# A change to a kernel

A Trainium2 kernel in raw Bass. Each change is traced through the code before it is run; then its result is given, and at the end why.

## The inputs

From the reference program:

~~~python
D_MODEL = 1024
BATCH = 1
SEQ = 256
DEPTH = 1
DEC_BATCH = 8
DEC_SEQ = 1
PAST_LEN = 1024
PAGE_SIZE = 128
H_A = 8
DH_A = 64
Q_BLOCK = 128
FORGET_BIAS = 7.0
H_B = 4
DK_B = 64
DV_B = 128
GLA_RANK = 16
GLA_TAU = 16.0
GLA_CHUNK = 64
N_EXPERTS = 32
TOP_K = 4
D_FF = 1024
SWIGLU_LIMIT = 7.0
SWIGLU_ALPHA = 1.702
MOE_BLOCK = 128
RMS_EPS = 1e-6
W_A = H_A * DH_A
WK_B = H_B * DK_B
WV_B = H_B * DV_B
IN_SIZES = (W_A, W_A, W_A, H_A, WK_B, WK_B, WV_B, WV_B, GLA_RANK, D_MODEL, D_MODEL)
D_IN = sum(IN_SIZES)
kernel_name = "fox_gla_parallel_moe_adaln_step"
_drawn_inputs = setup_inputs
def setup_inputs(seed: int = 0) -> dict:
    key = jax.random.key(seed)
    ks = jax.random.split(key, 40)
    n_pages = PAST_LEN // PAGE_SIZE
    n_phys = (DEC_BATCH * n_pages * 5) // 4
    f32 = jnp.float32
    def nrm(k, shape, scale):
        return jax.random.normal(k, shape, f32) * scale
    L = DEPTH
    d = D_MODEL
    inputs = {
        "x_prompt": nrm(ks[0], (BATCH, SEQ, d), 1.0),
        "x_sample": nrm(ks[1], (DEC_BATCH, DEC_SEQ, d), 1.0),
        "c_prompt": nrm(ks[2], (BATCH, d), 1.0),
        "c_sample": nrm(ks[3], (DEC_BATCH, d), 1.0),
        "cache_k": nrm(ks[4], (L, n_phys, PAGE_SIZE, H_A, DH_A), 1.0),
        "cache_v": nrm(ks[5], (L, n_phys, PAGE_SIZE, H_A, DH_A), 1.0),
        "cache_logf": jax.nn.log_sigmoid(FORGET_BIAS + nrm(ks[6], (L, n_phys, PAGE_SIZE, H_A), 1.0)),
        "state_gla": nrm(ks[7], (L, DEC_BATCH, H_B, DK_B, DV_B), 0.5),
        "page_table": jax.random.permutation(ks[8], n_phys)[:DEC_BATCH * n_pages]
                          .reshape(DEC_BATCH, n_pages).astype(jnp.int32),
        "g_mix": 1.0 + nrm(ks[9], (L, d), 0.01),
        "g_ffn": 1.0 + nrm(ks[10], (L, d), 0.01),
        "g_final": 1.0 + nrm(ks[11], (d,), 0.01),
        "w_ada": nrm(ks[12], (L, d, 6 * d), 0.5 * d ** -0.5),
        "b_ada": nrm(ks[13], (L, 6 * d), 0.01),
        "w_in": nrm(ks[14], (L, d, D_IN), d ** -0.5),
        "b_f": FORGET_BIAS + nrm(ks[15], (L, H_A), 0.5),
        "w_alpha": nrm(ks[16], (L, GLA_RANK, WK_B), GLA_RANK ** -0.5),
        "b_alpha": nrm(ks[17], (L, WK_B), 0.5),
        "g_gla": 1.0 + nrm(ks[18], (L, WV_B), 0.01),
        "w_branch": nrm(ks[19], (L, W_A + WV_B, d), W_A ** -0.5),
        "w_o": nrm(ks[20], (L, d, d), d ** -0.5),
        "w_router": nrm(ks[21], (L, d, N_EXPERTS), d ** -0.5),
        "b_router": nrm(ks[22], (L, N_EXPERTS), 0.01),
        "w_gu": nrm(ks[23], (L, N_EXPERTS, d, 2 * D_FF), d ** -0.5),
        "b_gu": nrm(ks[24], (L, N_EXPERTS, 2 * D_FF), 0.01),
        "w_d": nrm(ks[25], (L, N_EXPERTS, D_FF, d), D_FF ** -0.5),
        "b_d": nrm(ks[26], (L, N_EXPERTS, d), 0.01),
    }
    return inputs
def setup_inputs(seed=0):
    import zlib
    import numpy as np
    out = dict(_drawn_inputs(seed))
    spreads = {}
    factors = {'cache_k': 6.706,
     'cache_v': 5.467,
     'cache_logf': 200.0,
     'g_mix': 3.969,
     'g_ffn': 13.88,
     'g_final': 187.055,
     'g_gla': 30.05,
     'b_router': 24.821,
     'b_gu': 100.561,
     'b_d': 200.0}
    for name, (base, spread) in spreads.items():
        noise = np.random.default_rng([zlib.crc32(name.encode()), seed]).standard_normal(out[name].shape)
        drawn = base * np.exp(spread * noise) if base else spread * noise
        out[name] = __import__('jax').numpy.asarray(drawn.astype(out[name].dtype))
    for name, factor in factors.items():
        out[name] = (out[name] * factor).astype(out[name].dtype)
    return out
~~~

## The kernel

This version passes the check below. Parts that the changes do not touch are left out, as marked.

~~~python
from contextlib import ExitStack
import concourse.bass as bass
import numpy as np
from concourse import mybir
F32 = mybir.dt.float32
I32 = mybir.dt.int32
U32 = mybir.dt.uint32
ALU = mybir.AluOpType
ACT = mybir.ActivationFunctionType
AX_X = mybir.AxisListType.X
P = 128
D = 1024
# ... lines 13 to 18 left out
HB, DK, DV = 4, 64, 128
CH = 64
NCH = TP // CH
PAGES, PAGE, N_PHYS = 8, 128, 80
NE, TOPK, FF = 32, 4, 1024
# ... lines 24 to 28 left out
EPS = 1e-6
LIMIT, ALPHA = 7.0, 1.702
SCALE = DH ** -0.5
TAU = 16.0
NEG = -1e30
EXP_CLAMP = 80.0
QA, KA, VA, FA = 0, 512, 1024, 1536
QB, KB, VB = 1544, 1800, 2056
RB, ALR, GA, GB = 2568, 3080, 3096, 4120
TOK_TILES = [(0, 128), (128, 128), (256, 8)]
RING = ("ada0:0 ada1:1 ada2:2 ada3:3 qa:4 ka:5 K0:0 va:1 K1:2 fqk:3 K2:4 K3:0 vb:5 K4:2 rb:1 K5:4 K6:3 ga0:0 K7:5 "
        "ga1:2 ada4:4 ada5:1 ada6:3 V0:0 V1:5 V2:4 V3:1 state:3 gb0:0 V4:5 V5:4 V6:1 V7:2 ada7:5 gb1:4 ada8:1 ada9:2 "
        "ada10:3 ada11:5 wb0:0 wb1:1 wo0:2 wo1:3")
ITEMS = [pair.split(":")[0] for pair in RING.split()]
SLOT_OF = {pair.split(":")[0]: int(pair.split(":")[1]) for pair in RING.split()}
WIN = {"qa": (QA, 512), "ka": (KA, 512), "va": (VA, 512), "fqk": (QB, 512), "vb": (VB, 512),
       "rb": (RB, 512), "ga0": (GA, 512), "ga1": (GA + 512, 512), "gb0": (GB, 512), "gb1": (GB + 512, 512)}
SLOTS = 6
SLOT = 512 * KT
# ... lines 48 to 53 stand in the diff
N_SMALL = 800
def decoder_step(nc, x_prompt, x_sample, c_prompt, c_sample, cache_k, cache_v, cache_logf, state_gla,
                 page_table, g_mix, g_ffn, g_final, w_ada, b_ada, w_in, b_f, w_alpha, b_alpha, g_gla,
                 w_branch, w_o, w_router, b_router, w_gu, b_gu, w_d, b_d,
                 y_prompt, y_sample, k_prompt, v_prompt, logf_prompt, gla_prompt,
                 k_sample, v_sample, logf_sample, gla_sample):
    with ExitStack() as ctx:
        def sb(name, shape, dt=F32):
            return ctx.enter_context(nc.sbuf_tensor(name, shape, dt))
        def sem(name):
            return ctx.enter_context(nc.semaphore(name))
        ps = ctx.enter_context(nc.psum_tensor("ps", [P, 8, 512], F32))
        ring = sb("ring", [P, SLOTS, SLOT])
        ident = sb("ident", [P, P])
        ones = sb("ones", [P, P])
        before = sb("before", [P, P])
        after = sb("after", [P, P])
        causal = sb("causal", [P, 2 * P])
        keep_s_le_t = sb("keep_s_le_t", [P, CH])
# ... lines 73 to 83 left out
        hT = sb("hT", [P, KT, T])
        tok = sb("tok", [P, 3, D])
        zone = sb("zone", [P, 10560])
        k_tok = sb("k_tok", [P, 3, WA])
        v_tok = sb("v_tok", [P, 2, WA])
        oT = sb("oT", [P, 4, T])
# ... lines 90 to 96 left out
        rows_512 = sb("rows_512", [P, 512])
        def part(base, rows, off, *dims):
            n = int(np.prod(dims))
            ap = base[rows, off:off + n]
            if len(dims) == 2:
                return ap.rearrange("p (a b) -> p a b", b=dims[1])
            if len(dims) == 3:
                return ap.rearrange("p (a b c) -> p a b c", b=dims[1], c=dims[2])
            return ap
        ALLP = slice(0, P)
        q_dram = nc.dram_tensor("q_dram", [NS, WA], F32).ap()
        vb_dram = nc.dram_tensor("vb_dram", [NS, HB * DV], F32).ap()
        qT = part(zone, ALLP, 0, 4, T)
        kT = part(zone, ALLP, 1056, 4, T)
        vT = part(zone, ALLP, 2112, 4, T)
        qbT = part(zone, ALLP, 3168, 2, T)
        kbT = part(zone, ALLP, 3696, 2, T)
        vbT = part(zone, ALLP, 4224, 4, T)
        rbT = part(zone, ALLP, 5280, 4, T)
        gaT = [k_tok[:, :, :].rearrange("p a b -> p (a b)")[:, m * T:(m + 1) * T] if m < 4 else part(zone, ALLP, 6336 + (m - 4) * T if m < 6 else 1056 + (m - 6) * T, T)
               for m in range(KT)]
        gbT = part(zone, ALLP, 8448, KT, T)
        past_lf = tok[:, 0, 0:512].rearrange("p (a j) -> p a j", j=PAGES)
        past_suffix = tok[:, 0, 512:1024].rearrange("p (a j) -> p a j", j=PAGES)
        vec_rows = part(zone, slice(0, N_VEC), 0, P)
        k_new_rows, v_new_rows = k_tok[0:NS, 2, :], k_tok[32:32 + NS, 2, :]
        al_x = part(zone, ALLP, 6336, 2, T)
        al_d = part(zone, ALLP, 6864, 2 * NCH, CH)
        al_b = part(zone, ALLP, 7376, 2 * NCH, CH)
        e_q = part(zone, ALLP, 7888, 2 * NCH, CH)
        e_k = part(zone, ALLP, 8400, 2 * NCH, CH)
        e_b = part(zone, ALLP, 8912, 2 * NCH, CH)
        q_rows = part(zone, slice(0, NS), 9936, WA)
        moving = part(zone, ALLP, 9424, HB, TP)
        attn_flat = attn[:, :, :].rearrange("p a b -> p (a b)")
        k_flat = k_tok[:, :, :].rearrange("p a b -> p (a b)")
        mod_rows = rows_512[:, :]
        q_first = tok[:, :, :].rearrange("p a (b c) -> p (a b) c", c=WA)
        q_last = oT[:, :, :].rearrange("p a b -> p (a b)")[:, 0:2 * WA].rearrange("p (b c) -> p b c", c=WA)
        fT = part(attn_flat, slice(0, HA), 384, T)
        f_nabs = part(attn_flat, slice(0, HA), 648, T)
        alrT = part(attn_flat, slice(32, 48), 912, T)
        masked = rows_512[:, :]
        kd_tok = tok[:, 0, 0:512].rearrange("p (i c k) -> p i c k", i=2, c=NCH)
        stack = tok[:, 1:3, :].rearrange("p a b -> p (a b)").rearrange("p (c h v) -> p c h v", c=NCH, h=HB)
        c_rows = hT[0:9, :, :].rearrange("p a b -> p (a b)")[:, 0:D]
        junk = hT[:, :, :].rearrange("p a b -> p (a b)")[:, D + 64:2 * D + 64]
        rstd_diag = attn[:, 0, :].rearrange("p (t c) -> p t c", t=3)
        al_nabs = part(zone, ALLP, 8400, 2, T)
        ob_sq = part(zone, ALLP, 2112, 4, T)
        ob_rs = ob_sq
        obT = part(zone, ALLP, 0, 4, T)
        vb_rows = rows_512[0:NS, :]
        lf_rows = gla_S[0:NS * PAGES, :, :, :].rearrange("p a b c -> p (a b c)")
        acc = part(zone, ALLP, 0, KT, T)
        xg = part(zone, ALLP, 2112, KT, 4, CAP)
        gate_hid = part(zone, ALLP, 4160, 2 * FF)
        gate_v = part(zone, ALLP, 4160, FF)
        hid = part(zone, ALLP, 5184, FF)
        b_gu_rows = part(zone, ALLP, 6208, 2 * FF)
        pick = part(zone, ALLP, 8256, 2, 4, PCAP)
        put = part(zone, ALLP, 8704, 3, 4, CAP)
        putT = part(zone, ALLP, 9472, 2, T)
        place = part(zone, ALLP, 10000, 3, NE)
        gates = part(zone, ALLP, 10096, 3, NE)
        w_r = part(attn_flat, ALLP, 0, KT, NE)
        b_d_sb = k_flat[0:NE, 0:D]
        gatesT = k_flat[0:NE, D:D + T]
        logitsT = gatesT
        sq_zone = part(zone, ALLP, 0, KT, T)
# ... lines 167 to 174 stand in the diff
            off = at[0]
            at[0] += int(np.prod(dims))
            assert at[0] <= N_SMALL, at[0]
            return part(small, slice(0, rows), off, *dims)
        ssq = tiny(P, 3)
        rstd = tiny(P, 3)
        row_max = tiny(P, 16)
        row_sum = tiny(P, 16)
        row_inv = tiny(P, 16)
        b_last = tiny(P, 2 * NCH)
        la_new = tiny(P, 2, NS)
        qb_new = tiny(P, 2, NS, 2)
        qk_new = tiny(P, HA, NS)
        s_new = tiny(P, HA, NS)
        f_diag = tiny(NS, HA, NS)
        f_new = tiny(P, HA, NS)
        dec_max = tiny(P, HA * NS)
        dec_top = tiny(P, HA * NS)
        dec_diag = tiny(HA * NS, HA * NS)
# ... lines 194 to 198 left out
        logits = part(attn_flat, ALLP, 1024, 3, NE)
        rest = part(attn_flat, ALLP, 1120, 3, NE)
        chosen = part(attn_flat, ALLP, 1216, 3, NE)
        top8 = part(attn_flat, ALLP, 1312, 3, 8)
        keys8 = part(attn_flat, ALLP, 1336, 3, 8)
        xs_gain = part(attn_flat, ALLP, 256, KT, NS)
        b_r = part(attn_flat, ALLP, 320, NE)
        wr_gain = part(attn_flat, ALLP, 648, KT, NE)
        logit_bias = part(attn_flat, ALLP, 904, 3, NE)
        sq_sum = part(zone, ALLP, 2112, T)
# ... lines 209 to 211 left out
        row_t = attn_flat[:, 384:384 + T]
        landed = [sem(f"landed{s}") for s in range(SLOTS)]
# ... lines 214 to 218 left out
        named = {}
        def sig(name):
            if name not in named:
                named[name] = sem("s_" + name)
            return named[name]
        v_index, a_index, q_index = {}, {}, {}
        freed = {}
        slot_count = [0] * SLOTS
        landing = {}
        for item in ITEMS:
            s = SLOT_OF[item]
            slot_count[s] += 16 * (PAGES // 2 if item[0] in "KV" else 1)
            landing[item] = (s, slot_count[s])
        def slot_before(item):
            n = ITEMS.index(item)
            earlier = [other for other in ITEMS[:n] if SLOT_OF[other] == SLOT_OF[item]]
            return earlier[-1] if earlier else None
        def slot_ap(item):
            return ring[:, landing[item][0], :]
# ... lines 238 to 248 stand in the diff
            i = int(item[1:])
            return (i, n) if item[0] == "K" else (4 * (i // 4) + n % 4, 2 * (i % 4) + n // 4)
        def load_pages(eng, item, half, done, slot_free):
            slot = landing[item][0]
            rows = (cache_k if item[0] == "K" else cache_v)[0].rearrange("n s h d -> n s (h d)")
            order = range(half * PAGES // 2, (half + 1) * PAGES // 2)
            at_ = [b * PAGES + j for b, j in (page_of(item, n) for n in order)]
            pages = [eng.value_load(pages_row[0:1, a:a + 1], min_val=0, max_val=N_PHYS - 1) for a in at_]
            eng.wait_ge(*slot_free)
            for j, page in zip(order, pages):
                eng.dma_start(ring[:, slot, j * WA:(j + 1) * WA],
                              rows[bass.ds(page, 1), :, :].rearrange("a s c -> (a s) c")).then_inc(done, 16)
        block = ctx.enter_context(nc.Block())
        @block.tensor
        def _(pe):
            def vector_bank(ahead=0):
                n = len(v_index) + ahead
                if n >= 3:
                    pe.wait_ge(vector_free, n - 2)
# ... lines 268 to 302 left out
            for k in range(KT):
                bank = vector_bank()
                for t, (t0, tn) in enumerate(TOK_TILES):
                    ins = transpose(bank[:, t0:t0 + tn], tok[0:tn, t, k * P:(k + 1) * P])
                vector_filled(ins, f"xT{k}")
            def modulate(first, bank, n_parts):
                for n in n_parts:
                    item = f"ada{first + n}"
                    arrived(pe, item)
                    w = slot_ap(item)[:, 0:4096].rearrange("p (k c) -> p k c", k=2)
                    for kk in range(2):
                        for q in range(4):
                            ins = pe.matmul(bank[32 * q:32 * q + 32, :], cT[:, 2 * n + kk, :],
                                            w[:, kk, q * 512:(q + 1) * 512], start=(n == 0 and kk == 0),
                                            stop=(n == 3 and kk == 1), skip_group_check=True)
                    if n < 3:
                        release(ins, item)
                    else:
                        ins.then_inc(sig(f"mod{first // 4}_full"), 1)
                        freed[item] = (sig(f"mod{first // 4}_full"), 1)
# ... lines 323 to 338 left out
            def project(item, col, width, name, last=False, free=True):
                w = slot_ap(item)[:, 0:WIN[item][1] * KT].rearrange("p (k c) -> p k c", k=KT)
                c0 = col - WIN[item][0]
                bank = scalar_bank()
                for k in range(KT):
                    if name == "q0":
                        pe.wait_ge(sig("h_even" if k % 2 == 0 else "h_odd"), k // 2 + 1)
                    ins = pe.matmul(bank[0:width, 0:T], w[:, k, c0:c0 + width], hT[:, k, :],
                                    start=(k == 0), stop=(k == KT - 1))
                scalar_filled(ins, name)
                if last and free:
                    freed[item] = (scalar_full, len(a_index))
            def tiles(item, first, name, numbers, free=True):
                for i in numbers:
                    project(item, WIN[item][0] + first + i * P, P, f"{name}{i}",
                            last=(first + (i + 1) * P == WIN[item][1]), free=free)
# ... lines 355 to 376 left out
            for k in range(KT):
                pe.matmul(bank[0:HA, 0:T], w_f[:, k, :], hT[:, k, :], start=(k == 0), stop=(k == KT - 1),
                          skip_group_check=True)
                ins = pe.matmul(bank[32:48, 0:T], w_alr[:, k, :], hT[:, k, :], start=(k == 0), stop=(k == KT - 1),
# ... lines 381 to 449 left out
            def pair_scores(i):
                banks = [vector_bank(), vector_bank(ahead=1)]
                last = [None, None]
                for t in range(2):
                    c0, n = (0, P) if t == 0 else (P, 2 * P)
                    for f in range(2):
                        half = slice(64 * f, 64 * f + 64)
                        pe.matmul(banks[f][:, c0:c0 + n], qT[half, i, t * P:(t + 1) * P], kT[half, i, 0:n],
                                  start=True, stop=False)
                    for f in range(2):
                        half, row = slice(64 * f, 64 * f + 64), 64 * f + 2 * i + f
                        last[f] = pe.matmul(banks[f][:, c0:c0 + n], ident[half, row:row + 1].to_broadcast([64, P]),
                                            neg_cum[half, 0:n], start=False, stop=True)
                for f in range(2):
                    vector_filled(last[f], f"scores{2 * i + f}")
# ... lines 465 to 487 left out
            def gate_tile():
# ... lines 489 to 491 left out
                project(item, WIN[item][0] + m * P, P, f"{item}_{m}", last=(m == 3))
# ... lines 493 to 543 left out
            for c2 in range(2):
                bank = scalar_bank()
                for c in (2 * c2, 2 * c2 + 1):
                    for h in range(HB):
                        i, other = h // 2, 64 - 64 * (h % 2)
                        c0 = (c % 2) * 256 + i * DV
                        ins = pe.matmul(bank[other:other + 64, c0:c0 + DV], vbT[:, h, c * CH:(c + 1) * CH],
# ... lines 551 to 554 left out
            for i in range(2):
                banks, last = [vector_bank(), vector_bank(ahead=1)], [None, None]
                for c in range(NCH):
                    for f in range(2):
                        half, other = slice(64 * f, 64 * f + 64), slice(64 - 64 * f, 128 - 64 * f)
                        last[f] = pe.matmul(banks[f][other, c * CH:(c + 1) * CH], e_k[half, i * NCH + c, :],
                                            e_q[half, i * NCH + c, :], start=True, stop=True)
                for f in range(2):
                    vector_filled(last[f], f"A{i}{f}")
            pe.wait_ge(sig("kd"), 1)
            banks, last = [scalar_bank(), scalar_bank(ahead=1)], [None, None]
            for i in range(2):
                for c in range(NCH):
                    for f in range(2):
                        half, other = slice(64 * f, 64 * f + 64), slice(64 - 64 * f, 128 - 64 * f)
                        c0 = (i * NCH + c) * 64
                        last[f] = pe.matmul(banks[f][other, c0:c0 + 64], al_d[half, i * NCH + c, :],
                                            ident[half, 64 * f:64 * f + 64], start=True, stop=True)
            for f in range(2):
                scalar_filled(last[f], f"kd_tok{f}")
# ... lines 575 to 577 left out
            for i in range(2):
                banks, last = [vector_bank(), vector_bank(ahead=1)], [None, None]
                for c in range(NCH):
                    for f in range(2):
                        half, other = slice(64 * f, 64 * f + 64), slice(64 - 64 * f, 128 - 64 * f)
                        last[f] = pe.matmul(banks[f][half, c * DV:(c + 1) * DV], kd_tok[other, i, c, :],
                                            stack[other, c, 2 * i + f, :], start=True, stop=True)
                for f in range(2):
                    vector_filled(last[f], f"kv{i}{f}")
            for i in range(4, NS):
                cached_values(i)
            def gla_output(h):
                other = slice(64 - 64 * (h % 2), 128 - 64 * (h % 2))
                bank = vector_bank()
                for c in range(NCH):
                    rows = other if c == 0 else ALLP
                    ins = pe.matmul(bank[:, c * CH:(c + 1) * CH], stack[rows, c, h, :],
                                    moving[rows, h, c * CH:(c + 1) * CH], start=True, stop=True)
# ... lines 596 to 630 left out
            pe.wait_ge(sig("oT"), 1)
            wb = [slot_ap(f"wb{n}")[:, 0:4096].rearrange("p (k c) -> p k c", k=4) for n in range(2)]
            for m in range(KT):
                for n, src in enumerate((oT[:, :, :], obT)):
                    if m == 0 and n == 1:
                        pe.wait_ge(sig("gla_done"), 1)
# ... lines 637 to 669 left out
            def token_squares(sq, last):
                for t, (t0, tn) in enumerate(TOK_TILES):
                    pe.matmul(ps[0:tn, 5, 96 + t:97 + t], sq[:, t0:t0 + tn], ones[:, 0:1],
                              start=False, stop=last, skip_group_check=True)
                return pe.matmul(ps[:, 5, 99:99 + NS], ones[:, :], sq[:, TP:T],
                                 start=False, stop=last, skip_group_check=True)
            for m in range(KT):
                bank = vector_bank()
                for k in range(KT):
                    ins = pe.matmul(bank[:, 0:T], wo[k // 4][:, k % 4, m * P:(m + 1) * P], hT[:, k, :],
# ... lines 680 to 689 left out
            token_squares(sq_zone[:, KT - 1, :], True).then_inc(sig("x1_sums"), 1)
# ... lines 691 to 737 left out
            def gather(q, cold):
                pe.wait_ge(sig("pick_ready"), q + 1)
                for i in range(KT // 2):
                    if i >= 2:
                        pe.wait_ge(sig("read"), q * 10 + (i - 1))
                    elif not cold:
                        pe.wait_ge(sig("read"), q * 10 + (i - 1))
                    bank = ps[:, 6 + i % 2, :]
                    for kk in range(2):
                        k = 2 * i + kk
                        for t in range(2):
                            ins = pe.matmul(bank[:, kk * 4 * PCAP:(kk + 1) * 4 * PCAP], tok[:, t, k * P:(k + 1) * P],
# ... lines 750 to 752 left out
            def gather_half(par):
                if par == 0:
                    pe.wait_ge(sig("pick_ready"), 1)
                for i in range(2):
                    if par:
                        pe.wait_ge(sig("read"), 1 + i)
                    bank = ps[:, 6 + i, :]
                    for kk in range(4):
                        k = 4 * i + kk
                        for t in range(2):
                            ins = pe.matmul(bank[:, kk * 2 * PCAP:(kk + 1) * 2 * PCAP], tok[:, t, k * P:(k + 1) * P],
                                            pick[:, t, 2 * par:2 * par + 2, :].rearrange("p e s -> p (e s)"),
                                            start=(t == 0), stop=(t == 1))
                    ins.then_inc(sig("filled"), 1)
            def expert_slot(kind, i, n, edge):
                _, slot, value = expert_load(kind, i, n, edge)
                pe.wait_ge(landed[slot], value)
                return ring[:, slot, :]
            def gate_up(q, par, edge, cold, half_by_half=False):
                n = q * 2 + par
                if not cold:
                    if par == 0:
                        pe.wait_ge(sig("rows_ready"), q + 1)
# ... lines 776 to 785 stand in the diff
                        pe.wait_ge(sig("read"), 1 + s // 2 + 2 * par)
                    elif par == 0:
                        pe.wait_ge(sig("read"), q * 10 + (s + 1))
                    for kk in range(2):
# ... lines 790 to 802 stand in the diff
                    if par == 0 or first:
                        pe.wait_ge(sig("read"), q * 10 + (3 + 2 * par + g))
                    if par == 1:
                        pe.wait_ge(sig("added"), q * KT + (7 + g))
                    for k in range(4):
                        ins = transpose(ps[:, 6 + g, k * P:(k + 1) * P], hid[:, (4 * g + k) * P:(4 * g + k + 1) * P])
                    ins.then_inc(sig("filled"), 1)
            def turn_put(q):
                pe.wait_ge(sig("put_ready"), q + 1)
                for par in range(2):
                    pe.wait_ge(sig("read"), q * 10 + (7 + par))
                    for t, (t0, tn) in enumerate(TOK_TILES):
                        ins = transpose(ps[:, 6 + par, t0:t0 + tn],
                                        put[0:tn, t, 2 * par:2 * par + 2, :].rearrange("p e s -> p (e s)"))
                    ins.then_inc(sig("filled"), 1)
            def down(q, par, edge, cold):
                n = q * 2 + par
                if not cold:
                    pe.wait_ge(sig("ye_ready"), n)
                for s in range(2):
                    pe.wait_ge(sig("read"), q * 10 + (5 + 2 * par + s))
                    w = [expert_slot("dn", 2 * s + j, n, edge)[:, 0:4096].rearrange("p (k c) -> p k c", k=4)
                         for j in range(2)]
                    for kk in range(4):
                        k = 4 * s + kk
                        for c in range(2):
                            for j in range(2):
                                ins = pe.matmul(ps[64 * j:64 * j + CAP, 4 + c, :], hidT[:, k, j * CAP:(j + 1) * CAP],
                                                w[j][:, kk, c * 512:(c + 1) * 512],
                                                start=(k == 0), stop=(k == KT - 1), skip_group_check=True)
                                if kk == 3 and c == 1:
                                    ins.then_inc(sig("slots_used"), 1)
            def combine(q, last):
                pe.wait_ge(sig("ye_ready"), q * 2 + 2)
                pe.wait_ge(sig("read"), q * 10 + 10)
                for m in range(KT):
                    if m >= 2:
                        pe.wait_ge(sig("added"), q * KT + (KT + m - 1))
                    elif not last:
                        pe.wait_ge(sig("read"), q * 10 + (15 + m))
                    for par in range(2):
                        ins = pe.matmul(ps[:, 6 + m % 2, 0:T], ye_tok[par][:, m * P:(m + 1) * P], putT[:, par, :],
                                        start=(par == 0), stop=(par == 1))
                    ins.then_inc(sig("summed"), 1)
            def quad(q, first, last, cold):
                gate_up(q, 0, first, cold)
                if first:
                    if cold:
                        gather_half(1)
                        turn_gates()
                    gate_up(q, 1, False, False, cold)
                    turn_hidden(q, 0, cold, first)
                    if cold:
                        output_bias()
                else:
                    down(q - 1, 1, False, False)
                    turn_hidden(q, 0, cold, first)
                    combine(q - 1, False)
                    gate_up(q, 1, False, False)
                down(q, 0, False, cold)
                turn_hidden(q, 1, cold, first and not cold)
                turn_put(q)
                if not last:
                    gather(q + 1, False)
            def one_round(rnd):
                q = rnd * QUADS
                cold = isinstance(rnd, int)
                if not cold:
                    pe.wait_ge(sig("added"), q * KT + KT)
                if cold:
# ... lines 873 to 875 left out
                quad(q, True, False, cold)
# ... lines 877 to 889 left out
            for g in range(2):
                pe.wait_ge(sig("yT"), 4 * g + 4)
                for t, (t0, tn) in enumerate(TOK_TILES):
                    bank = scalar_bank()
                    for k in range(4):
                        ins = transpose(bank[0:tn, k * P:(k + 1) * P], hT[:, 4 * g + k, t0:t0 + tn])
                    scalar_filled(ins, f"y_tok{t}{g}")
        @block.scalar
        def _(act):
# ... lines 899 to 915 left out
            def copy_out(dst, name, rows=P, cols=T, func=ACT.Copy, scale=1.0):
                bank = take(name)
                src = bank[0:rows, 0:cols]
# ... lines 919 to 930 left out
            for t, (t0, tn) in enumerate(TOK_TILES):
                if t:
                    act.wait_ge(sig("ssq"), t)
                nc.scalar.activation(junk[0:tn, :], tok[0:tn, t, :], ACT.Square,
# ... lines 935 to 944 left out
            for k in range(1, KT, 2):
                nc.scalar.activation(hT[:, k, 0:TP], hT[:, k, 0:TP], ACT.Identity, bias=modT[:, k, 0:1],
# ... lines 947 to 960 left out
            def token_rows(name, t):
                dst = k_tok if name == "k" else v_tok
                out = dst[:, t, :] if t < 2 else k_new_rows if name == "k" else v_new_rows
                copy_out(out, f"{name}_tok{t}", rows=TOK_TILES[t][1], cols=512)
# ... lines 965 to 1026 left out
            for off in (6336, 1056):
                late = part(zone, ALLP, off, 2 * T)
# ... lines 1029 to 1056 left out
            for n in range(4):
                t, g = n // 2, n % 2
                act.wait_ge(sig("h2_full"), n + 1)
                nc.scalar.activation(tok[:, t, g * 512:(g + 1) * 512], ps[:, H2_BANKS[n], :], ACT.Copy,
# ... lines 1061 to 1063 left out
            def take_gathered(q):
                for i in range(KT // 2):
                    act.wait_ge(sig("filled"), q * 10 + (i + 1))
                    for kk in range(2):
                        k = 2 * i + kk
                        ins = nc.scalar.activation(
                            xg[:, k, :, 0:PCAP],
                            ps[:, 6 + i % 2, kk * 4 * PCAP:(kk + 1) * 4 * PCAP].rearrange("p (e s) -> p e s", s=PCAP),
                            ACT.Identity, bias=modT[:, 24 + k, 0:1], scale=gain2[:, k, 0:1])
                    ins.then_inc(sig("read"), 1)
            def take_half(par):
                for i in range(2):
                    act.wait_ge(sig("filled"), 2 * par + i + 1)
                    for kk in range(4):
                        k = 4 * i + kk
                        ins = nc.scalar.activation(
                            xg[:, k, 2 * par:2 * par + 2, 0:PCAP],
                            ps[:, 6 + i, kk * 2 * PCAP:(kk + 1) * 2 * PCAP].rearrange("p (e s) -> p e s", s=PCAP),
# ... lines 1082 to 1095 left out
            def take_output(q, par, last):
                act.wait_ge(sig("slots_used"), down_done(q * 2 + par, last))
                for c in range(2):
                    ins = nc.scalar.activation(ye_tok[par][:, c * 512:(c + 1) * 512], ps[:, 4 + c, :], ACT.Copy)
                ins.then_inc(sig("ye_ready"), 1)
            def quad(q, first, last):
                sigmoid(q, 0)
                if not first:
# ... lines 1104 to 1109 left out
                if not last:
                    take_gathered(q + 1)
            def one_round(rnd):
                q = rnd * QUADS
                if isinstance(rnd, int):
# ... lines 1115 to 1123 left out
            act.wait_ge(sig("gla_stored"), 32)
# ... lines 1125 to 1134 left out
            for g in range(2):
                for t, (t0, tn) in enumerate(TOK_TILES):
                    copy_out(tok[0:tn, t, g * 512:(g + 1) * 512], f"y_tok{t}{g}", rows=tn, cols=512)
        @block.vector
        def _(dve):
# ... lines 1140 to 1181 left out
            for k in range(KT):
                ins = V.tensor_tensor(hT[:, k, :], xT[:, k, :], take("rstd")[:, 0:T], ALU.mult)
# ... lines 1184 to 1188 left out
            chain(V.tensor_tensor(hT[:, :, TP:T], hT[:, :, TP:T], gain1[:, :, 1:9], ALU.mult))
            chain(V.tensor_tensor(hT[:, :, TP:T], hT[:, :, TP:T], modT[:, 0:KT, 1:9], ALU.add))
            for k in range(0, KT, 2):
                V.tensor_scalar(hT[:, k, 0:TP], hT[:, k, 0:TP], gain1[:, k, 0:1], modT[:, k, 0:1], ALU.mult,
# ... lines 1193 to 1367 left out
            for s in range(10):
# ... lines 1369 to 1393 left out
                if s % 2 == 1 and s >= 3:
                    i = (s - 3) // 2
                    give(V.tensor_copy(oT[:, i, 0:TP], take(f"o{i}")[:, 0:TP]), f"o{i}")
# ... lines 1397 to 1449 left out
            for f in range(2):
                half = slice(64 * f, 64 * f + 64)
                ins = V.tensor_tensor(oT[half, :, TP:T], o_new[half, :, :], inv4[half, :, f, :], ALU.mult)
            ins.then_inc(sig("oT"), 1)
# ... lines 1454 to 1466 left out
            ins.then_inc(sig("gla_done"), 1)
            modulation(1)
            dve.wait_ge(scalar_free, a_index["gb1_3"])
            for m in range(KT):
                give(V.tensor_tensor(hT[:, m, :], take(f"y0_{m}")[:, 0:T], gaT[m], ALU.mult), f"y0_{m}")
                give(V.tensor_tensor(gbT[:, m, :], take(f"y1_{m}")[:, 0:T], gbT[:, m, :], ALU.mult), f"y1_{m}",
                     then_read=True)
                ins = V.tensor_tensor(hT[:, m, :], hT[:, m, :], gbT[:, m, :], ALU.add)
# ... lines 1475 to 1512 left out
            dve.wait_ge(sig("x1_sums"), 1)
# ... lines 1514 to 1541 left out
            chain(V.tensor_reduce(rounds_f[:, 0:1], bank[:, 3 * NE:4 * NE], AX_X, ALU.max))
            for t in range(2):
                ins = V.scalar_tensor_tensor(out=place[:, t, :], in0=bank[:, t * NE:(t + 1) * NE], scalar=1.0,
                                             in1=chosen[:, t, :], op0=ALU.add, op1=ALU.mult)
            chain(ins)
            chain(V.tensor_scalar(place[:, 0:2, :], place[:, 0:2, :], -1.0, None, ALU.add))
            def set_pick(q):
                for t in range(2):
                    ins = V.tensor_tensor(pick[:, t, :, :], slots_iota[:, :].unsqueeze(1).to_broadcast([P, 4, PCAP]),
                                          place[:, t, bass.ds(q * 4, 4)].unsqueeze(2).to_broadcast([P, 4, PCAP]),
                                          ALU.is_equal)
                ins.then_inc(sig("pick_ready"), 1)
            def set_put(q, qq):
                dve.wait_ge(sig("filled"), q * 10 + 4)
                dve.wait_ge(sig("pick_ready"), q + 1)
                for t in range(2):
                    V.tensor_tensor(put[:, t, :, 0:PCAP], pick[:, t, :, :],
                                    gates[:, t, bass.ds(qq * 4, 4)].unsqueeze(2).to_broadcast([P, 4, PCAP]), ALU.mult)
                V.tensor_tensor(put[0:NS, 2, :, PCAP:CAP], ident[0:NS, 0:NS].unsqueeze(1).to_broadcast([NS, 4, NS]),
                                gates[0:NS, 2, bass.ds(qq * 4, 4)].unsqueeze(2).to_broadcast([NS, 4, NS]), ALU.mult)\
# ... lines 1562 to 1567 stand in the diff
                if after_turn is not None:
                    dve.wait_ge(sig("filled"), after_turn)
                V.tensor_scalar(hid, ps[:, 2:4, :].rearrange("p a b -> p (a b)"),
                                LIMIT, -LIMIT, ALU.min, ALU.max).then_inc(sig("up_clipped"), 1)
                dve.wait_ge(sig("up_clipped"), n + 1)
                V.scalar_tensor_tensor(out=hid, in0=hid, scalar=1.0, in1=gate_v, op0=ALU.add, op1=ALU.mult)\
                    .then_inc(sig("up_times_gate"), 1)
                dve.wait_ge(sig("up_times_gate"), n + 1)
                dve.wait_ge(sig("sig_ready"), n + 1)
                V.tensor_tensor(hid, hid, sig_v, ALU.mult).then_inc(sig("hid_ready"), 1)
            def add_quad(q):
                for m in range(KT):
                    dve.wait_ge(sig("summed"), q * KT + (KT + m + 1))
                    V.tensor_tensor(acc[:, m, :], acc[:, m, :], ps[:, 6 + m % 2, 0:T], ALU.add)\
                        .then_inc(sig("added"), 1)
            def quad(q, qq, first, last, cold):
                swiglu(q, 0, first)
                set_put(q, qq)
                if first:
# ... lines 1587 to 1589 left out
                if not last:
                    set_pick(qq + 1)
                if cold:
                    output_bias()
                swiglu(q, 1, False, q * 10 + 6 if first else None)
                if not last:
                    set_rows(qq + 1)
            def one_round(rnd):
                q = rnd * QUADS
                cold = isinstance(rnd, int)
                if not cold:
# ... lines 1601 to 1605 left out
                if cold:
# ... lines 1607 to 1610 left out
                quad(q, 0, True, False, cold)
# ... lines 1612 to 1651 left out
            for k in range(KT):
                V.scalar_tensor_tensor(out=hT[:, k, :], in0=xT[:, k, :], scalar=vec["g_final"][:, k:k + 1],
                                       in1=row_t, op0=ALU.mult, op1=ALU.mult).then_inc(sig("yT"), 1)
        @block.sync
        def _(sp):
# ... lines 1657 to 1659 left out
            def load(item):
                earlier = slot_before(item)
                if item[0] not in "KV" and earlier is not None:
                    sp.wait_ge(*freed[earlier])
                    if earlier == "state":
                        sp.wait_ge(sig("state_stored"), 16)
                s, _ = landing[item]
                dst = ring[:, s, :]
                if item[0:3] == "ada":
                    a = int(item[3:])
                    part_no, kp = a // 4, a % 4
                    sp.dma_start(dst[:, 0:4096].rearrange("p (k c) -> p k c", k=2),
                                 w_ada[0].rearrange("(k p) c -> p k c", p=P)[
                                     :, 2 * kp:2 * kp + 2, part_no * 2048:(part_no + 1) * 2048])\
                        .then_inc(landed[s], 16)
                elif item == "qa":
                    for c, done in ((0, landed[s]), (256, sig("qa_second"))):
                        sp.dma_start(dst[:, 0:512 * KT].rearrange("p (k c) -> p k c", k=KT)[:, :, c:c + 256],
                                     w_in[0].rearrange("(k p) c -> p k c", p=P)[:, :, QA + c:QA + c + 256])\
                            .then_inc(done, 16)
                elif item in WIN:
                    c0, n_cols = WIN[item]
                    sp.dma_start(dst[:, 0:n_cols * KT].rearrange("p (k c) -> p k c", k=KT),
                                 w_in[0].rearrange("(k p) c -> p k c", p=P)[:, :, c0:c0 + n_cols])\
                        .then_inc(landed[s], 16)
                elif item[0] in "KV":
                    b = int(item[1:])
                    if not loaded_pages[0]:
                        sp.wait_ge(sig("pages"), 32)
                        loaded_pages[0] = True
                    load_pages(sp, item, 0, landed[s], freed[earlier])
                elif item == "state":
                    sp.dma_start(dst[:, 0:NS * 2 * DV].rearrange("p (a v) -> p a v", v=DV),
                                 state_gla[0].rearrange("b (i f) k v -> (f k) (b i) v", f=2))\
                        .then_inc(landed[s], 16)
                else:
                    w = w_branch if item[1] == "b" else w_o
                    r = int(item[2:])
                    sp.dma_start(dst[:, 0:4096].rearrange("p (k c) -> p k c", k=4),
                                 w[0].rearrange("(k p) c -> p k c", p=P)[:, 4 * r:4 * r + 4, :])\
                        .then_inc(landed[s], 16)
            def store(dst, src):
                sp.dma_start(dst, src).then_inc(sig("stored_early"), 16)
            for item in ITEMS:
                load(item)
                if item == "ada0":
                    sp.dma_start(tok[:, 0:2, :], x_prompt[0].rearrange("(t p) d -> p t d", p=P))\
                        .then_inc(sig("x_tok"), 16)
                    sp.dma_start(tok[0:NS, 2, :], x_sample.rearrange("b s d -> (b s) d"))\
                        .then_inc(sig("x_tok"), 16)
                if item == "K0":
                    w_in_rows = w_in[0].rearrange("(k p) c -> p k c", p=P)
                    for col, n, at in ((FA, HA, 0), (ALR, 16, HA * KT)):
                        sp.dma_start(thin[:, at:at + KT * n].rearrange("p (k c) -> p k c", k=KT),
                                     w_in_rows[:, :, col:col + n]).then_inc(sig("thin_columns"), 16)
                if item == "ga0":
                    sp.wait_ge(vector_free, v_index["f_tok"])
                    sp.wait_ge(scalar_free, a_index["v_tok2"])
                    for src, new, d_p, d_s in ((k_tok, k_new_rows, k_prompt, k_sample),
                                               (v_tok, v_new_rows, v_prompt, v_sample)):
                        store(d_p[0, 0].rearrange("(t p) h d -> p t (h d)", p=P), src[:, 0:2, :])
                        store(d_s[0].rearrange("b s h d -> (b s) (h d)"), new)
                    store(logf_prompt[0, 0].rearrange("(t p) h -> p t h", p=P), f_tok[:, 0:2, :])
# ... lines 1723 to 1740 stand in the diff
                        sp.wait_ge(sig("slots_used"), number + (1 - SLOTS))
                    s, e = i // 2, pair * 2 + i % 2
                    if kind == "gu":
                        src, k = gu[bass.ds(e, 1), :, 2 * s:2 * s + 2, :], 2
                    else:
                        src, k = dn[bass.ds(e, 1), :, 4 * s:4 * s + 4, :], 4
                    sp.dma_start(ring[:, slot, 0:4096].rearrange("p (k c) -> p k c", k=k),
                                 src.rearrange("e p k c -> (e p) k c")).then_inc(landed[slot], 16)
# ... lines 1749 to 1755 stand in the diff
                    load_expert("dn", n + p, p, False)
                load_expert("dn", n + (PAIRS - 1), PAIRS - 1, True)
            load_round(0)
            sp.wait_ge(sig("rounds"), 1)
            rounds = sp.value_load(rounds_i[0:1, 0:1], min_val=1, max_val=MAX_ROUNDS)
            with sp.If(rounds > 1):
                with sp.Fori(1, rounds) as rnd:
                    load_round(rnd)
            for g in range(2):
                cols = slice(g * 512, (g + 1) * 512)
                sp.wait_ge(scalar_free, a_index[f"y_tok1{g}"])
                sp.dma_start(y_prompt[0].rearrange("(t p) d -> p t d", p=P)[:, :, cols], tok[:, 0:2, cols])\
                    .then_inc(sig("stored"), 16)
                sp.wait_ge(scalar_free, a_index[f"y_tok2{g}"])
                sp.dma_start(y_sample.rearrange("b s d -> (b s) d")[:, cols], tok[0:NS, 2, cols])\
                    .then_inc(sig("stored"), 16)
            sp.wait_ge(sig("stored_early"), 16 * 6)
            sp.wait_ge(sig("stored"), 64)
        @block.gpsimd
        def _(pool):
# ... lines 1776 to 1829 left out
            for i in range(2):
                nc.gpsimd.dma_start(gla_prompt[0, 0, 2 * i:2 * i + 2].rearrange("f k v -> (f k) v"),
                                    gla_S[:, NCH - 1, i, :]).then_inc(sig("gla_stored"), 16)
# ... lines 1833 to 1840 left out
            pool.wait_ge(sig("gla_stored"), 32)
            pool.wait_ge(sig("state_stored"), 16)
_INS = ["x_prompt", "x_sample", "c_prompt", "c_sample", "cache_k", "cache_v", "cache_logf", "state_gla",
        "page_table", "g_mix", "g_ffn", "g_final", "w_ada", "b_ada", "w_in", "b_f", "w_alpha", "b_alpha",
        "g_gla", "w_branch", "w_o", "w_router", "b_router", "w_gu", "b_gu", "w_d", "b_d"]
_OUTS = [(1, TP, D), (NS, 1, D), (1, 1, TP, HA, DH), (1, 1, TP, HA, DH), (1, 1, TP, HA), (1, 1, HB, DK, DV),
         (1, NS, 1, HA, DH), (1, NS, 1, HA, DH), (1, NS, 1, HA), (1, NS, HB, DK, DV)]
def kernel(**inputs):
# ... lines 1849 to 1852 left out
    for name in _INS:
        a = np.ascontiguousarray(inputs[name])
        arrays[f"in_{name}"] = a
        args.append(nc.dram_tensor(f"in_{name}", a.shape, mybir.dt.from_np(a.dtype), kind="ExternalInput").ap())
    for i, shape in enumerate(_OUTS):
        args.append(nc.dram_tensor(f"out_{i}", shape, F32, kind="ExternalOutput").ap())
# ... lines 1859 to 1861 left out
~~~

## The check

Each version is built for the chip and then run in the instruction-level simulator with its race detector on. The run must end, and the outputs must be finite and agree with the reference within bounds. A version can fail by a data race, a semaphore race, a deadlock, NaN or inf, wrong values, a read of memory that it has not written, or a refusal by the build. The simulator fills memory that was never written with NaN and refuses most reads of bytes that still belong to an earlier tile.

## Change 1, to the kernel above

~~~diff
--- before.py
+++ after.py
@@ -48,6 +48,7 @@
 H2_BANKS = (0, 1, 6, 7)
 LAST = ["gb1", "ada11", "wb0", "wb1", "wo0", "wo1"]
 EXPERT_SLOTS = [SLOT_OF[item] for item in LAST]
+SPARES = 2
 VEC_ROWS = {"b_ada": (0, 48), "g_mix": (48, 8), "g_ffn": (56, 8), "g_final": (64, 8), "g_gla": (72, 4),
             "b_alpha": (76, 2)}
 N_VEC = 78
@@ -167,8 +168,17 @@
         hidT = oT[:, :, :].rearrange("p a b -> p (a b)")[:, 0:KT * P].rearrange("p (k c) -> p k c", c=P)
         sig_v = attn_flat[:, 0:FF]
         ye_tok = [v_tok[:, :, :].rearrange("p a b -> p (a b)"), gla_S[:, :, :, :].rearrange("p a b c -> p (a b c)")]
-        spare = [[gate_hid[:, c * 512:(c + 1) * 512] for c in range(4)],
-                 [ye_tok[c // 2][:, (c % 2) * 512:(c % 2 + 1) * 512] for c in range(4)]]
+        hT_flat = hT[:, :, :].rearrange("p a b -> p (a b)")
+        oT_flat = oT[:, :, :].rearrange("p a b -> p (a b)")
+        put_512 = part(zone, ALLP, 8704, 512)
+        spare = {6: [[(gate_hid, 0, 2 * FF)], [(ye_tok[0], 0, FF), (ye_tok[1], FF, FF)]],
+                 7: [[(hT_flat, 0, 2 * FF)], [(zone, 0, 2 * FF)]],
+                 5: [[(oT_flat, 0, FF), (tok[:, 2, :], FF, FF)],
+                     [(attn_flat, 0, FF), (rows_512, FF, 512), (put_512, FF + 512, 512)]]}
+        def spare_columns(i, kk, c):
+            for home, c0, width in spare[i][kk]:
+                if c0 <= c * 512 < c0 + width:
+                    return home[:, c * 512 - c0:(c + 1) * 512 - c0]
         expert_row = dec_scores[:, :, :].rearrange("p a b -> p (a b)")[:, 0:4 * CAP].rearrange("p (e c) -> p e c", c=CAP)
         at = [0]
         def tiny(rows, *dims):
@@ -238,11 +248,12 @@
         def arrived(eng, item):
             eng.wait_ge(landed[landing[item][0]], landing[item][1])
         def gate_up_done(n, first):
-            return n * 12 + (8 if first else 4)
+            return n * 12 + (8 if first else 4) - SPARES
         def down_done(n, last):
-            return n * 12 + (12 if last else 20)
+            return n * 12 + (12 if last else 20) - SPARES
         def expert_load(kind, i, n, edge):
             at_ = (i if edge else i - 4) if kind == "gu" else (8 + i if edge else 16 + i)
+            at_ -= 0 if kind == "gu" and edge and isinstance(n, int) and n == 0 else SPARES
             slot = EXPERT_SLOTS[at_ % SLOTS]
             return n * 12 + at_, slot, (n * 2 + (at_ // SLOTS + 1)) * 16 + slot_count[slot]
         def page_of(item, n):
@@ -776,10 +787,11 @@
                     pe.wait_ge(sig("up_clipped"), n)
                     gate_bias(par, range(4))
                 for s in range(4):
-                    in_spare = cold and edge and s == 3
-                    if in_spare:
-                        pe.wait_ge(sig("spare_landed"), 48)
-                    w = [None if in_spare and j == 0 else
+                    in_spare = [cold and edge and 2 * s + j >= 8 - SPARES for j in range(2)]
+                    for j in range(2):
+                        if in_spare[j]:
+                            pe.wait_ge(sig(f"spare{2 * s + j}_landed"), 16 * sum(len(h) for h in spare[2 * s + j]))
+                    w = [None if in_spare[j] else
                          expert_slot("gu", 2 * s + j, n, edge)[:, 0:4096].rearrange("p (k c) -> p k c", k=2)
                          for j in range(2)]
                     if cold or (par == 1 and half_by_half):
@@ -790,13 +802,11 @@
                         k = 2 * s + kk
                         for c in range(4):
                             for j in range(2):
-                                rows = spare[kk][c] if w[j] is None else w[j][:, kk, c * 512:(c + 1) * 512]
+                                rows = spare_columns(2 * s + j, kk, c) if in_spare[j] else w[j][:, kk, c * 512:(c + 1) * 512]
                                 ins = pe.matmul(ps[64 * j:64 * j + CAP, c, :], xg[:, k, 2 * par + j, :], rows,
                                                 start=False, stop=(k == KT - 1), skip_group_check=True)
                                 if kk == 1 and c == 3:
-                                    ins.then_inc(sig("slots_used"), 1)
-                                if cold and edge and s == 0 and kk == 1 and c == 2 and j == 0:
-                                    ins.then_inc(landed[EXPERT_SLOTS[0]], 16)
+                                    ins.then_inc(sig("spares_used" if in_spare[j] else "slots_used"), 1)
             def turn_hidden(q, par, cold, first):
                 pe.wait_ge(sig("hid_ready"), q * 2 + (par + 1))
                 for g in range(2):
@@ -1562,6 +1572,8 @@
                     .then_inc(sig("put_ready"), 1)
             def swiglu(q, par, first, after_turn=None):
                 n = q * 2 + par
+                if isinstance(n, int) and n == 0:
+                    dve.wait_ge(sig("spares_used"), SPARES)
                 dve.wait_ge(sig("slots_used"), gate_up_done(n, first))
                 V.tensor_scalar(gate_v, ps[:, 0:2, :].rearrange("p a b -> p (a b)"),
                                 LIMIT, None, ALU.min).then_inc(sig("gate_ready"), 1)
@@ -1723,18 +1735,29 @@
                     store(logf_sample[0].rearrange("b s h -> (b s) h"), f_tok[0:NS, 2, :])
             gu = w_gu[0].rearrange("e (k p) c -> e p k c", p=P)
             dn = w_d[0].rearrange("e (k p) c -> e p k c", p=P)
-            def load_spare():
-                sp.wait_ge(sig("gla_done"), 1)
-                sp.wait_ge(sig("gla_stored"), 32)
-                for out, k, c0, width in ((gate_hid, 6, 0, 2 * FF), (ye_tok[0], 7, 0, FF), (ye_tok[1], 7, FF, FF)):
-                    sp.dma_start(out, w_gu[0, 0, k * P:(k + 1) * P, c0:c0 + width]).then_inc(sig("spare_landed"), 16)
+            def load_spare(i, kk, n):
+                home, c0, width = spare[i][kk][n]
+                k = 2 * (i // 2) + kk
+                sp.dma_start(home[:, 0:width], w_gu[0, i % 2, k * P:(k + 1) * P, c0:c0 + width])\
+                    .then_inc(sig(f"spare{i}_landed"), 16)
+            def load_whole_spare(i):
+                for kk in range(2):
+                    for n in range(len(spare[i][kk])):
+                        load_spare(i, kk, n)
             def load_expert(kind, n, pair, edge, phase_one=False):
                 for i in range(8 if kind == "gu" else 4):
                     number, slot, _ = expert_load(kind, i, n, edge)
-                    if phase_one and i == 2:
-                        load_spare()
-                    if phase_one and i == 6:
-                        continue
+                    if phase_one and kind == "gu" and edge:
+                        if i == 2:
+                            sp.wait_ge(sig("gla_done"), 1)
+                            sp.wait_ge(sig("gla_stored"), 32)
+                            load_whole_spare(6)
+                        if i == 6:
+                            continue
+                        if i == 7:
+                            sp.wait_ge(sig("x1_sums"), 1)
+                            load_whole_spare(7)
+                            continue
                     if phase_one and number < SLOTS:
                         sp.wait_ge(*freed[LAST[number]])
                     else:
@@ -1749,7 +1772,7 @@
             def load_round(rnd):
                 n, phase_one = rnd * PAIRS, isinstance(rnd, int)
                 load_expert("gu", n, 0, True, phase_one)
-                load_expert("gu", n + 1, 1, False)
+                load_expert("gu", n + 1, 1, False, phase_one)
                 load_expert("dn", n, 0, False)
                 with sp.Fori(1, PAIRS - 1) as p:
                     load_expert("gu", n + (p + 1), p + 1, False)
~~~

### Trace

1. The diff, hunk by hunk.
   - `SPARES = 2` is added.
   - `spare` becomes a dict of homes for loads 6, 7 and 5: `gate_hid`, `ye_tok`, `hT_flat`, `zone[0:2048]`, `oT_flat`, `tok[:, 2, :]` and others. `spare_columns` is the lookup.
   - `gate_up_done`, `down_done` and `expert_load` subtract `SPARES`, except in `expert_load` for gate/up with `edge` and integer n == 0.
   - PE `gate_up` waits on `spare6_landed` and `spare7_landed`, increments `spares_used` for spares, and loses its increment of `landed[EXPERT_SLOTS[0]]`.
   - DVE `swiglu` waits `spares_used >= 2` at n == 0.
   - SP loads spare 6 at i == 2 and spare 7 at i == 7, skipping ring loads 6 and 7.
   - `phase_one` is passed to the second gate/up load.

2. Numbering of loads. `EXPERT_SLOTS` is [4, 5, 0, 1, 2, 3].
   - n=0 gate/up: at_ = i, and 6 and 7 are skipped, so numbers are 0..5.
   - n=1 gate/up, not edge: at_ = i-4-2, number 12+i-6 = 6..13.
   - n=0 down, not edge: 16+i-2 = 14..17.
   - n=2 gate/up: 24-6+i = 18..25, then n=1 down: 12+14+i = 26..29.
   - Last pair's down, edge: (PAIRS-1)*12 + 6..9, ending at 12*PAIRS-3.
   - The next round's n is a register, so at_ = i-2 and numbering starts at 12*PAIRS-2.
   
   There is no gap and no repeat.

3. Negative at_. For i=0 in a later round, at_ = -2: -2 % 6 = 4 and -2 // 6 = -1, so the landed value is (2n+0)*16 + base. Number 12n-2 has quotient 2n-1, so it is the 2n-th load of that slot, which agrees.

4. Was the removed `landed[EXPERT_SLOTS[0]]` increment still needed? It stood in for skipped load 6 in slot 4. Number 6 is now a real load into slot 4: for n=1, at_=-6, its landed value is (2-1+1)*16 = 32 above the base. Number 0 gave 16 and number 6 gives another 16. Number 7 does the same in slot 5. The counts meet without the increment.

5. Ring reuse. SP waits `number + (1 - SLOTS)`: number 6 needs `slots_used >= 1`, number 13 needs 8. PE increments `slots_used` only for non-spare loads, in order 0..5, then 6..13, then 14..17. Number 6's predecessor in slot 4 is number 0, the first increment. The end of the ring part of n=0 is 6, and `gate_up_done(0, True)` = 8-2 = 6. `gate_up_done(1, False)` = 12+4-2 = 14, matching 13+1. `down_done(0, False)` = 18, matching 17+1. A later round's first gate/up ends at 12n+6, matching 8-2; the edge down ends at 12n+10, matching 12-2.

6. Does `slots_used >= 6` let DVE read PSUM too early at n=0? The s=3 matmuls increment only `spares_used`, with kk=1, c=3 for j=0 and j=1. DVE waits for both before `V.tensor_scalar(gate_v, ps[:, 0:2...` . The Trainium skill's TensorE page states that matmuls start and complete in program order, so the increment on the last j covers banks 0..3. This also covers `gate_v` and `hid` overwriting `gate_hid`, the home of spare 6.

7. Spare contents. For i=6, PE has s=3, j=0; SP loads k = 2*3+kk = 6, 7 of expert 0. For i=7, j=1, expert 1, k = 6 to `hT_flat`, k = 7 to `zone`. `spare_columns(6, 1, 2)`: home `ye_tok[0]` covers 0..1023, so the next, c0=1024, gives `ye_tok[1][:, 0:512]`. (7, 1, 3) gives `zone[:, 1536:2048]`. Widths fit: `hT` holds 8*264 = 2112 columns, `v_tok` 1024.

8. Completion counts. Spare 6 has three DMAs, wait 48; spare 7 has two, wait 32. Each semaphore is used by its own set and PE awaits the full total, so partial engine counts cannot satisfy it. `spares_used` is only raised by PE at n=0 and never reset on a printed line.

9. Is `hT` free when SP writes it? The readers are the output-projection matmuls `wo[k // 4]..., hT[:, k, :]`, on PE before `token_squares(sq_zone[:, KT - 1, :], True).then_inc(sig("x1_sums"), 1)`. SP waits for `x1_sums` first. In-order completion covers those reads, and the DVE writes of `hT` precede them. The next printed writer is the final `out=hT[:, k, :]`, on DVE after the `spares_used` wait. Lines 1029–1056 and 1514–1541 are left out, and no printed line names `hT` there.

10. Is `zone[0:2048]` free? `obT` (0..1055) and late gate columns (1056..1583) are consumed before the output projection. Of `sq_zone` (0..2111) the token-square matmuls, the last of which carries `x1_sums`, read block `KT - 1`; DVE reads the other blocks into `sq_sum`, and PE waits for `sig("sq_sum")` before those matmuls. `sq_sum` starts at 2112, and `xg` at 2112, both past 2048. `acc` (0..2111) shares the bytes: its printed writers are `add_quad`, later than the first `swiglu`. DVE's `output_bias()` stands after `swiglu(q, 0, first)`, hence behind `spares_used`, and PE's after `turn_hidden`. The body of `output_bias` is left out, but the call's place is printed.

11. Spare 6 keeps its earlier guards, `gla_done` and `gla_stored >= 32`, at the same i == 2. Its homes are overwritten by `swiglu` and `take_output`, both after gate/up n=0; `take_output` waits 18.

12. Can the `x1_sums` wait stall SP in a cycle? Before it SP has issued loads 0..5, whose waits are `freed[LAST[..]]`, set by work up to the output projection. `x1_sums` comes from PE before any expert matmul and needs no expert load on a printed line. PE's s=3 then waits for spare 7, already issuable. Load 6, behind it, needs `slots_used >= 1`, which s=0 gives.

13. `phase_one` on the n=1 load: edge is False, and numbers 6..13 are not below 6, so the ordinary wait is taken. In later rounds `phase_one` is False, all eight are loaded, and PE's `cold` is False, so no spare is read. The i=5 spare entry is only a table; `8 - SPARES` = 6 excludes it.

14. Operands: the moving rows are 128×512 fp32 in SBUF from partition 0, within the 512 limit. Semaphores grow by two net; the total cannot be formed from the printed lines.

15. Weighing: numbering, landed values, PSUM release and buffer lifetimes all agree. The riskiest new access is the SP DMA into `hT` and `zone[0:2048]`; `sp.wait_ge(sig("x1_sums"), 1)` closes it in front and the `spares_used` wait behind. What remains is a use of either range in left-out lines. The forecast is that the version passes.

Verdict before the run: it passes the check (chance of passing: 84 in 100).

### Result

The version passed the check. It also gave the right result on a Trainium2 chip.

## Why change 1 passed

A near version failed with a data race:

~~~text
PsumBankConflict: PSUM bank conflict (core 0): DVE READ(ps) and the earlier PE WRITE(ps) both use PSUM bank 0, partitions 0-31, and nothing orders them: the earlier instruction is PE instruction #1072 and engine DVE is only synchronized with PE instructions through #1063.
Prior Instruction I-1415 :  PE Matmult out=[dt.float32@ps_set:[[4096, 64], [1, 512]]] in=[dt.float32@v_tok_set:[[1024, 128], [1, 512]], dt.float32@zone_set+3904:[[10560, 128], [1, 64]]] start_tensor_calc=False stop_tensor_calc=True tile_size=(128, 64) tile_position=(0, 0) 
[cut]
~~~

From that version to this one:

~~~diff
--- before.py
+++ after.py
@@ -806,6 +806,6 @@
                                 ins = pe.matmul(ps[64 * j:64 * j + CAP, c, :], xg[:, k, 2 * par + j, :], rows,
                                                 start=False, stop=(k == KT - 1), skip_group_check=True)
-                                if kk == 1 and c == 3 and not in_spare[j]:
-                                    ins.then_inc(sig("slots_used"), 1)
+                                if kk == 1 and c == 3:
+                                    ins.then_inc(sig("spares_used" if in_spare[j] else "slots_used"), 1)
             def turn_hidden(q, par, cold, first):
                 pe.wait_ge(sig("hid_ready"), q * 2 + (par + 1))
@@ -1573,4 +1573,6 @@
             def swiglu(q, par, first, after_turn=None):
                 n = q * 2 + par
+                if isinstance(n, int) and n == 0:
+                    dve.wait_ge(sig("spares_used"), SPARES)
                 dve.wait_ge(sig("slots_used"), gate_up_done(n, first))
                 V.tensor_scalar(gate_v, ps[:, 0:2, :].rearrange("p a b -> p (a b)"),
~~~

The riskiest place is the hand-over of PSUM banks 0 to 3 from PE to DVE at n = 0. `gate_up_done(0, True)` is now 0 + 8 - 2 = 6, and the six ring loads 0 to 5 supply those six increments of `slots_used`. The s = 3 matmuls read the spare homes and come after all of them, so that count alone says nothing about them.

Two lines close the gap. On PE, `ins.then_inc(sig("spares_used" if in_spare[j] else "slots_used"), 1)` marks the kk = 1, c = 3 matmul of each spare. On DVE, `dve.wait_ge(sig("spares_used"), SPARES)` stands ahead of the read of `ps[:, 0:2, :]`.

The near version has `and not in_spare[j]` and no such wait. Its message names the result: a PE matmul in bank 0 with a 512-column operand in `v_tok`, the home of `ye_tok[0]`, hence a spare-6 matmul, is #1072, while DVE is synchronized only through #1063. Reading `ps` while PE writes the same bank and quadrant is the collision the Trainium skill's PSUM page describes.

A count of two means that the last s = 3 matmul has completed: the j = 1 increment is the later of the two, and the TensorE page has matmuls complete in program order.

The trace in hindsight. The forecast was right. Step 6 decided it: it asked whether `slots_used >= 6` frees the banks too early and closed that with the `spares_used` wait, the line whose absence the near version's message shows.

Step 8's "`spares_used` is only raised by PE at n=0" holds, and so does step 14's "Semaphores grow by two net": `spare_landed` goes, and `spare6_landed`, `spare7_landed` and `spares_used` come, so three arrive and one leaves.

Steps 9 and 10 rested partly on left-out lines for `hT` and `zone`; the pass settles in the simulator that no race or wrong value arises there, and the chip run gave the right result.

To carry over. When some matmuls of a PSUM group stop incrementing the semaphore that its reader counts, check that the reader also waits on an increment carried by the group's last matmul or by a later one.
